# A change to a kernel

A Trainium2 kernel in Tile for eight cores. Each change is traced through the code before it is run; then its result is given, and at the end why.

## The inputs

From the reference program:

~~~python
D_MODEL = 1024
BATCH = 1
SEQ = 256
DEPTH = 2
HEAD_DIM = 64
BRANCH_WIDTH = D_MODEL // 2
MIX_WIDTH = 2 * BRANCH_WIDTH
IN_WIDTH = 4 * MIX_WIDTH
N_HEADS_A = BRANCH_WIDTH // (2 * HEAD_DIM)
N_HEADS_B = BRANCH_WIDTH // HEAD_DIM
N_HEADS_C = BRANCH_WIDTH // HEAD_DIM
N_HEADS_D = BRANCH_WIDTH // HEAD_DIM
DIL_PAIRS = ((128, 1), (512, 4), (2048, 16))
MOBA_BLOCK = 256
MOBA_TOPK = 3
MOBA_CHUNK = 32
Q_BLOCK = 128
N_EVEN = (DEPTH + 1) // 2
N_ODD = DEPTH // 2
EPS = 1e-6
NEG_INF = -1e30
kernel_name = 'hybrid_diff_dilated_moba_stickbreak'
_drawn_inputs = setup_float32
def setup_float32(seed: int = 0) -> dict:
    key = jax.random.key(0)
    ks = jax.random.split(key, 15)
    f32 = jnp.float32
    def nrm(k, shape, sd):
        return jax.random.normal(k, shape, f32) * sd
    return {
        'x': nrm(ks[0], (BATCH, SEQ, D_MODEL), 1.0),
        'c': nrm(ks[1], (BATCH, D_MODEL), 1.0),
        'norm_w': 1.0 + nrm(ks[2], (DEPTH, D_MODEL), 0.02),
        'w_mod': nrm(ks[3], (DEPTH, D_MODEL, 3 * D_MODEL), 0.5 * D_MODEL ** -0.5),
        'b_mod': nrm(ks[4], (DEPTH, 3 * D_MODEL), 0.02),
        'w_in': nrm(ks[5], (DEPTH, D_MODEL, IN_WIDTH), D_MODEL ** -0.5),
        'w_out': nrm(ks[6], (DEPTH, MIX_WIDTH, D_MODEL), MIX_WIDTH ** -0.5),
        'a_q_norm': 1.0 + nrm(ks[7], (N_EVEN, HEAD_DIM), 0.02),
        'a_k_norm': 1.0 + nrm(ks[8], (N_EVEN, HEAD_DIM), 0.02),
        'a_lambda': nrm(ks[9], (N_EVEN, 4, HEAD_DIM), 0.1),
        'a_subln': 1.0 + nrm(ks[10], (N_EVEN, 2 * HEAD_DIM), 0.02),
        'b_q_norm': 1.0 + nrm(ks[11], (N_EVEN, HEAD_DIM), 0.02),
        'b_k_norm': 1.0 + nrm(ks[12], (N_EVEN, HEAD_DIM), 0.02),
        'c_q_norm': 1.0 + nrm(ks[13], (N_ODD, HEAD_DIM), 0.02),
        'c_k_norm': 1.0 + nrm(ks[14], (N_ODD, HEAD_DIM), 0.02),
    }
def setup_float32(seed=0):
    import zlib
    import numpy as np
    out = dict(_drawn_inputs(seed))
    spreads = {}
    factors = {'norm_w': 8.0,
     'b_mod': 3.503,
     'a_q_norm': 8.0,
     'a_k_norm': 8.0,
     'a_lambda': 8.0,
     'a_subln': 8.0,
     'b_q_norm': 8.0,
     'b_k_norm': 8.0,
     'c_q_norm': 8.0,
     'c_k_norm': 8.0}
    for name, (base, spread) in spreads.items():
        noise = np.random.default_rng([zlib.crc32(name.encode()), seed]).standard_normal(out[name].shape)
        drawn = base * np.exp(spread * noise) if base else spread * noise
        out[name] = __import__('jax').numpy.asarray(drawn.astype(out[name].dtype))
    for name, factor in factors.items():
        out[name] = (out[name] * factor).astype(out[name].dtype)
    return out
def setup_inputs():
    return {k: jnp.asarray(v).astype(jnp.bfloat16) for k, v in setup_float32(0).items()}
~~~

## The kernel

This version passes the check below.

~~~python
import math
import numpy as np
import ml_dtypes
from concourse import mybir
import concourse.bass as bass
F32 = mybir.dt.float32
BF = mybir.dt.bfloat16
FR = mybir.dt.float32r
H = mybir.dt.float16
ALU = mybir.AluOpType
AF = mybir.ActivationFunctionType
AX = mybir.AxisListType
ALL = [list(range(8))]
EPS = 1e-6
NEG = -1e30
def input_shard_spec():
    every = ("core_a", "core_b", "hbm")
    return {
        "w_mod": (None, None, every),
        "b_mod": (None, every),
        "w_out": (None, None, every),
    }
class _Op:
    def __init__(self, eng, fn, reads, writes, cost, tail):
        self.eng, self.fn, self.reads, self.writes, self.cost, self.tail = eng, fn, reads, writes, cost, tail
        self.deps, self.users, self.ins, self.start, self.end, self.rank, self.fills, self.boost, self.local, self.anchor = set(), [], None, None, None, 0.0, 0, 0.0, 0.0, None
        self.ring = None
        self.banks = ()
class _Planner:
    def __init__(self, nc, filler):
        self.nc, self.filler, self.ops, self.last, self.keys = nc, filler, [], {}, {}
        self.holds, self.pe_end = [], 0.0
        self.lns, self.tanh_after = [], None
    def after_last(self, chain, op):
        if chain in self.last:
            op.deps.add(self.last[chain])
        self.last[chain] = op
    def hold_begin(self):
        self.holds.append([len(self.ops), None])
    def hold_end(self):
        self.holds[-1][1] = len(self.ops)
    @staticmethod
    def region(ap):
        size = {"float32": 4, "float32r": 4, "int32": 4}.get(str(ap.dtype).split(".")[-1], 2)
        dims = list(ap.ap)
        step = abs(dims[0][0]) or 1
        lo = hi = ap.offset % step if dims[0][0] else 0
        for st, n in dims[1:]:
            d = st * (n - 1)
            lo, hi = lo + min(d, 0), hi + max(d, 0)
        p0 = ap.offset // step if dims[0][0] else 0
        return (str(ap.tensor.name), lo * size, (hi + 1) * size, p0, p0 + dims[0][1], "PSUM" in str(ap.space))
    def add(self, eng, fn, reads, writes, cost, tail, chain=None, deps=()):
        op = _Op(eng, fn, [self.region(a) for a in reads], [self.region(a) for a in writes], cost, tail)
        for kind, regs in (("r", op.reads), ("w", op.writes)):
            for g in regs:
                for other, okind, og in self.keys.get(g[0], ()):
                    if kind == "r" and okind == "r":
                        continue
                    over = g[1] < og[2] and og[1] < g[2] and g[3] < og[4] and og[3] < g[4]
                    bank = g[5] and (other.eng == "PE") != (eng == "PE")
                    if (over or bank) and other is not op and not {eng, other.eng} <= {"DMAQ", "SP"}:
                        op.deps.add(other)
        for kind, regs in (("r", op.reads), ("w", op.writes)):
            for g in regs:
                self.keys.setdefault(g[0], []).append((op, kind, g))
        for g in op.writes:
            if g[5] and eng == "PE":
                if g[0] in self.last:
                    op.deps.add(self.last[g[0]])
                self.last[g[0]] = op
        op.deps.update(deps)
        op.wide = any(not g[5] and g[0].startswith(WIDE) for g in op.reads)
        op.banks = {g[0] for g in op.reads + op.writes if g[5]}
        if chain is not None:
            if chain in self.last:
                op.deps.add(self.last[chain])
            self.last[chain] = op
        self.ops.append(op)
        return op
    def plan(self, lat):
        for op in self.ops:
            op.edges = [(d, d.tail + lat(d, op)) for d in op.deps]
            for d, w in op.edges:
                d.users.append((op, w))
        for op in reversed(self.ops):
            op.guess = max(45.0, 0.55 * op.cost) if op.eng == "PE" else op.cost
            op.rank = op.guess + max((w + u.rank for u, w in op.users), default=op.tail) + op.boost
            if op.anchor is not None:
                op.rank = op.anchor
        for i, op in enumerate(self.ops):
            op.rank += op.local + SHIFT.get(i, 0)
        free, left = {}, {op: len(op.deps) for op in self.ops}
        ready = {}
        for op in self.ops:
            if not left[op]:
                ready.setdefault(op.eng, []).append((0.0, op))
        order = []
        todo = dict.fromkeys(self.ops)
        held = [set(self.ops[a:b]) for a, b in self.holds]
        begun, h0 = [False] * len(held), [len(h) for h in held]
        clock, turn, stale, banks = _Clock(), {}, True, {}
        while any(ready.values()):
            if stale:
                for op in todo:
                    t = free.get(op.eng, 0.0)
                    for d, w in op.edges:
                        e = d.end + w
                        if e > t:
                            t = e
                    op.start, op.end = t, t + op.guess
                stale = False
            best = None
            for eng, lst in ready.items():
                if not lst:
                    continue
                if eng in ("ACT", "DVE"):
                    lst = [(max([t] + [banks[b][1] + 140.0 for b in o.banks if b in banks and banks[b][0] != eng]), o) for t, o in lst]
                t0 = max(free.get(eng, 0.0), min(t for t, _ in lst))
                if eng == "DMAQ":
                    first = min(lst, key=lambda e: e[0])[1]
                    op = min((e for e in lst if e[0] <= t0 and (e[1].ring or e[1] is first)),
                             key=lambda e: (turn.get(e[1].ring, -1), e[0]))[1]
                else:
                    op = max((o for t, o in lst if t <= t0 + 20), key=lambda o: o.rank)
                t = max(t0, next(t for t, o in lst if o is op))
                if best is None or t < best[0] - 60 or t < best[0] + 60 and op.rank > best[2].rank:
                    best = (t, eng, op)
            t, eng, op = best
            if eng != "DMAQ":
                late = [u for u in todo if u.eng == eng and t + 20 < u.start < t + op.guess and u.rank > op.rank]
                if late:
                    u = max(late, key=lambda o: o.rank)
                    if u.start + u.guess + op.rank < t + op.guess + u.rank:
                        fits = [(w, o) for w, o in ready[eng] if max(t, w) + o.guess <= u.start]
                        if fits:
                            w, op = max(fits, key=lambda e: e[1].rank)
                            t = max(t, w)
                        else:
                            free[eng] = u.start
                            continue
            ready[eng] = [e for e in ready[eng] if e[1] is not op]
            del todo[op]
            stale = True
            if eng == "PE":
                for i, h in enumerate(held):
                    begun[i] = begun[i] or op in h
                    h.discard(op)
                since = self.pe_end
                t, op.cost, op.fills = clock.run(since, t, op, t - since > (GAP if t > 9000 else 200) and not any(begun[i] and h0[i] for i in range(len(held))))
                h0 = [len(h) for h in held]
                self.pe_end = t + op.cost
            op.start, op.end = t, t + op.cost
            if eng == "DMAQ":
                turn[op.ring] = t
            free[eng] = op.end
            if eng in ("ACT", "DVE"):
                for b in op.banks:
                    banks[b] = (eng, op.end)
            order.append(op)
            for u, _ in op.users:
                left[u] -= 1
                if not left[u]:
                    ready.setdefault(u.eng, []).append((max(d.end + w for d, w in u.edges), u))
        self.order = order
        for op in order:
            for _ in range(op.fills):
                self.filler()
            op.ins = op.fn()
        return order
GAP = 600
SHIFT = {}
WIDE = ("idr", "onesr", "qT_", "hT", "sqx", "oj", "sqa", "rr", "rs2")
class _Clock:
    TICK, BUSY, START = 3413.3, 3200, 8700
    def __init__(self):
        self.cols = {}
    def rate(self, k):
        if self.cols.get(k - 1, 0) < self.BUSY:
            return 0.834
        return 0.417 if self.cols.get(k - 2, 0) < self.BUSY else 0.513
    def step(self, t, n):
        k = int((t + self.START) // self.TICK)
        self.cols[k] = self.cols.get(k, 0) + n
        return n * self.rate(k)
    def run(self, t, start, op, free):
        fills = 0
        while free and start - t > 100:
            k = int((t + self.START) // self.TICK)
            if t + 512 * self.rate(k) > start - 60:
                break
            if self.cols.get(k, 0) >= self.BUSY:
                t = (k + 1) * self.TICK - self.START
                continue
            t += self.step(t, 512)
            fills += 1
        n = op.cost
        return start, max(110.0 if n <= 16 and op.wide else 30.0 if n <= 16 else 26.0, self.step(start, n) + 3), fills
class _Engine:
    def __init__(self, planner, eng, real):
        self._p, self._e, self._r = planner, eng, real
    def __getattr__(self, name):
        real = getattr(self._r, name)
        def call(*args, **kw):
            aps = [a for a in list(args) + list(kw.values()) if hasattr(a, "ap") and hasattr(a, "tensor")]
            out = kw.get("out", args[0] if args else None)
            acc = [kw["accum_out"]] if kw.get("accum_out") is not None else []
            if name == "tensor_tensor_reduce":
                acc = [args[-1]]
            writes = [out] + acc
            reads = [a for a in aps if not any(a is w for w in writes)]
            if name == "matmul" and not kw.get("start", True):
                reads = reads + [out]
            cost = _cost(self._e, name, out, reads, bool(acc))
            op = self._p.add(self._e, lambda: real(*args, **kw), reads, writes, cost, 0.0)
            if AF.Ln in args:
                self._p.lns.append(op)
            if AF.Tanh in args and self._p.tanh_after is not None:
                op.deps.add(self._p.tanh_after)
            return op
        return call
def _cost(eng, name, out, reads, acc):
    n = max([math.prod(a.shape[1:]) for a in [out] + reads if a.shape[0] == out.shape[0]] or [1])
    aps = sum(n > 4 * math.prod(a.shape[1:]) for a in reads)
    psum = any("PSUM" in str(a.space) for a in [out] + reads)
    four = any("32" in str(a.dtype) for a in [out] + reads if 4 * math.prod(a.shape[1:]) >= n)
    if eng == "PE":
        return math.prod(out.shape[1:])
    if eng == "DVE":
        if name == "tensor_tensor_scan":
            return 50 + 2.1 * n
        if name in ("tensor_tensor", "tensor_reduce", "tensor_tensor_reduce", "scalar_tensor_tensor") or psum:
            return 66 + 1.04 * n + 63 * (aps if name not in ("tensor_tensor", "tensor_reduce") else 0)
        return 66 + (0.6 if four else 0.3) * n + 63 * aps
    if eng == "ACT":
        return (55 if psum else 95) + 0.85 * n + 93 * max(0, len(reads) - 1)
    return (505 if n < 2 else 664 if n == 2 else 983) if name == "tensor_tensor" and n <= 8 else 120 + (2.2 if name == "tensor_tensor" else 0.95) * n
def _tables():
    q = np.arange(256)[:, None]
    k = np.arange(256)[None, :]
    dist = (q - k).astype(np.float64)
    cnt = ((dist >= 0) & (dist <= 128)).astype(int)
    cnt += ((dist >= 0) & (dist % 4 == 0)).astype(int)
    cnt += ((dist >= 0) & (dist % 16 == 0)).astype(int)
    lc = np.where(cnt > 0, np.log(np.maximum(cnt, 1)), 0.0)
    tab = np.zeros((8, 128, 1408), np.float64)
    cst = np.zeros((8, 128, 24), np.float32)
    for r in range(8):
        for m in range(2):
            if r < 4:
                s = 2.0 ** (-2 * (r + 1))
                t = np.where(dist >= 0, -s * dist, NEG)
            else:
                s = 2.0 ** -(2 * (r - 4) + m + 1)
                t = np.where(cnt > 0, lc - s * dist, NEG)
            hi = t.astype(ml_dtypes.bfloat16).astype(np.float64)
            lo = np.where(t > NEG / 2, t - hi, 0.0)
            tab[r, :, m * 512 : m * 512 + 256] = hi[128:]
            tab[r, :, m * 512 + 256 : m * 512 + 512] = lo[128:]
        s = 2.0 ** -(r + 1)
        tab[r, :, 1024:1280] = np.where(dist >= 0, -s * dist, NEG)[128:]
        tab[r, :, 1280:1408] = np.where(dist > 0, 0.0, NEG)[:128, :128]
        c = cst[r]
        a = r < 4
        c[:, 0:2] = [1.0, 1.0] if a else [1.0, 0.0]
        c[:, 2:4] = [0.0, 0.0] if a else [0.0, 1.0]
        c[:, 4] = -1.0 if a else 0.0
        c[:, 5] = 0.8 if a else 0.0
        c[:, 6] = 0.0 if a else 1.0
        c[:, 7] = -0.5 if a else 0.0
        c[:, 8] = 0.125 if a else 0.0
        c[:, 9] = 0.0 if a else 0.125
        c[:, 16 + r] = 1.0
    return tab.astype(ml_dtypes.bfloat16), cst
def kernel(tc, ins, outs):
    nc = tc.nc
    tab_np, cst_np = _tables()
    tab_d = nc.inline_tensor(tab_np, name="postab")
    cst_d = nc.inline_tensor(cst_np, name="corecst")
    ET = mybir.EngineType
    with tc.sbuf_pool(name="sb", bufs=1) as sb, tc.psum_pool(name="psum", bufs=1) as pp:
        with tc.manual_schedule(engines={ET.PE, ET.Activation, ET.DVE, ET.SP, ET.Pool}):
            _body(tc, ins, outs, nc, tab_d, cst_d, sb, pp)
def _body(tc, ins, outs, nc, tab_d, cst_d, sb, pp):
    x_in = ins["x"][0]
    xs = [sb.tile([128, 1024], BF, name=f"xs{t}") for t in range(2)]
    wm = [sb.tile([128, 8, 384], BF, name=f"wm{l}") for l in range(2)]
    wsrc = [ins["w_mod"][l].rearrange("(p k) n -> p k n", p=128) for l in range(2)]
    c_sb = sb.tile([128, 8], BF, name="c_sb")
    c_in = ins["c"][0].rearrange("(p k) -> p k", p=128)
    halves = (slice(0, 3), slice(3, 8))
    early = [nc.sync.dma_start(out=wm[0][:, h], in_=wsrc[0][:, h]) for h in halves]
    early.append(nc.sync.dma_start(out=xs[0][:], in_=x_in[0:128, :]))
    pid = nc.sync.partition_id()
    nc.scalar.preload_act_table_set("natural_log_exp_and_others")
    ztile = sb.tile([128, 512], BF, name="ztile")
    nc.vector.memset(ztile[:], 0.0)
    BK = [pp.tile([128, 512], F32, name=f"bank{i}") for i in range(8)]
    def tl(shape, dt, name):
        return sb.tile(shape, dt, name=name)
    pl = _Planner(nc, lambda: nc.tensor.matmul(BK[4][:], lhsT=ztile[:, 0:128], rhs=ztile[:], start=True, stop=True))
    V, S, G, T = (_Engine(pl, e, r) for e, r in (("DVE", nc.vector), ("ACT", nc.scalar), ("POOL", nc.gpsimd), ("PE", nc.tensor)))
    def dma(out, in_, ns, via="SP", gate=None, done=None):
        real = {"SP": nc.sync, "ACT": nc.scalar, "POOL": nc.gpsimd}[via]
        def issue():
            if done is not None:
                return done
            d = real.dma_start(out=out, in_=in_)
            if gate is not None:
                tc.add_manual_dep(
                    d.ins, gate.ins.ins.name,
                    mybir.DependencyInfo(mybir.DependencyClass.Sync, mybir.DependencyReason.DATA), reason="load order",
                )
            return d
        sbuf_in = "DRAM" not in str(in_.space)
        op = pl.add(via, issue, [in_] if sbuf_in else [], [] if sbuf_in else [out], 500.0 if via == "POOL" else 60.0, 0.0, chain=via,
                    deps=() if gate is None else (gate,))
        pl.add("DMAQ", lambda: None, [], [] if sbuf_in else [out], float(ns), 900.0, deps=(op,)).ring = via
        return op
    def lat(d, u):
        if u.eng == "DMAQ":
            return {"POOL": 480.0, "ACT": 1150.0}.get(d.eng, 1050.0)
        if d.eng == "DMAQ":
            return 0.0
        if d.eng == u.eng:
            return {"PE": 0.0, "SP": 0.0, "POOL": 60.0}.get(d.eng, 140.0)
        if d.eng == "PE":
            return 200.0
        slow = 110.0 if u.eng == "PE" and u.wide else 0.0
        return slow + {("DVE", "PE"): 180.0, ("ACT", "PE"): 240.0, ("POOL", "DVE"): 80.0}.get((d.eng, u.eng), 140.0)
    def gather(cc, sem, dst, src, ns, how="R p f -> S p R f", anchor=None):
        def send():
            cc[0].remote_dma_broadcast_einops(dst, src, remote_sem=cc[0].sems[sem], repeat=how)
            return cc[0].wait_inc(cc[0].sems[sem], 16, acquire=[dst])
        op = pl.add("POOL", send, [src], [dst], 90.0, 0.0, deps=(cc_open[0],))
        cc_open.append(op)
        pl.add("DMAQ", lambda: None, [], [dst], float(ns), 360.0, deps=(op,)).anchor = anchor
    cc_open = []
    def open_cc(outs_, sems):
        held = []
        def enter():
            m = tc.collective(replica_groups=ALL, shared_outs=outs_, sems=sems)
            held.extend([m.__enter__(), m])
        cc_open[:] = [pl.add("POOL", enter, [], [], 60.0, 0.0, chain="cc")]
        return held
    def close_cc(held):
        pl.add("POOL", lambda: held[1].__exit__(None, None, None), [], [], 10.0, 0.0, chain="cc",
               deps=tuple(cc_open))
    bm = tl([1, 2, 384], BF, "bm")
    cst = tl([128, 24], F32, "cst")
    wb0 = tl([128, 8, 512], BF, "wb0")
    tab0 = tl([128, 2, 2, 256], BF, "tab0")
    tab1 = tl([128, 384], BF, "tab1")
    stg = tl([16, 128], BF, "stg")
    stn = tl([16, 128], BF, "stn")
    alam = tl([128, 4, 64], BF, "alam")
    tsrc = tab_d[:].rearrange("r p n -> p r n")
    xo = tl([128, 2, 128], BF, "xo")
    wob = [tl([128, 8, 128], BF, f"wob{l}") for l in range(2)]
    wb1 = tl([128, 8, 8, 64], BF, "wb1")
    src1 = ins["w_in"][1].rearrange("(k p) (t n) -> p k t n", p=128, t=8)
    def load_w0(k, gate=None):
        src = ins["w_in"][0][k * 128 : (k + 1) * 128, :].rearrange("p (t n) -> p t n", t=8)
        dma(wb0[:, k, :].rearrange("p (t c) -> p t c", t=4),
            src[:, bass.ds((pid // 4) * 4, 4), bass.ds((pid % 4) * 128, 128)], 728, gate=gate)
    dma(c_sb[:], c_in, 56, via="ACT")
    dma(bm[:], ins["b_mod"][:, :].unsqueeze(0), 5, via="ACT")
    for h in range(2):
        dma(wm[0][:, halves[h]], wsrc[0][:, halves[h]], (880, 1470)[h], done=early[h])
    dma(xs[0][:], x_in[0:128, :], 761, done=early[2])
    dma(xs[1][:], x_in[128:256, :], 761)
    dma(cst[:], cst_d[:].rearrange("r p n -> p r n")[:, bass.ds(pid, 1), :], 68)
    for k in range(2):
        load_w0(k)
    idf = tl([128, 128], F32, "idf")
    idr = tl([128, 128], FR, "idr")
    idb = tl([128, 128], BF, "idb")
    idh = tl([128, 128], H, "idh")
    onesr = tl([128, 128], FR, "onesr")
    onesf = tl([128, 128], F32, "onesf")
    one2 = tl([1, 2], BF, "one2")
    epsc = tl([128, 1], F32, "epsc")
    mhalf = tl([128, 4], F32, "mhalf")
    G.memset(idf[:], 1.0)
    G.affine_select(idf[:], idf[:], [[-1, 128]], ALU.is_equal, 0.0, base=0, channel_multiplier=1)
    V.memset(stg[:], 0.0)
    dma(stn[:], ins["norm_w"].rearrange("l (t p) -> (l t) p", p=128), 23, via="POOL")
    for i, n in enumerate(["a_q_norm", "a_k_norm", "b_q_norm", "b_k_norm", "c_q_norm", "c_k_norm"]):
        dma(stg[i : 1 + i, :].rearrange("p (a b) -> p a b", a=2), ins[n][0:1, :].unsqueeze(1).to_broadcast([1, 2, 64]),
            1, via="POOL")
    dma(stg[6:7, :], ins["a_subln"][0:1, :], 1, via="POOL")
    dma(alam[:], ins["a_lambda"][0].partition_broadcast(128), 182, via="POOL")
    V.memset(epsc[:], EPS)
    kvm = tl([128, 2], F32, "kvm")
    V.memset(kvm[:], 0.0)
    V.memset(one2[:], 0.0)
    V.memset(one2[:, 0:1], 1.0)
    V.memset(mhalf[:], -0.5)
    V.tensor_copy(idh[:], idf[:])
    V.tensor_copy(idb[:], idf[:])
    V.tensor_copy(idr[:], idf[:])
    V.memset(onesf[:], 1.0)
    V.tensor_copy(onesr[:], onesf[:])
    VV = [tl([128, 4, 64], H, f"VV{t}") for t in range(2)]
    VC = [v[:, 0:2, :].rearrange("p a b -> p (a b)") for v in VV]
    VD = [v[:, 2:4, :].rearrange("p a b -> p (a b)") for v in VV]
    In = [tl([128, 257], F32, f"In{t}") for t in range(2)]
    qTC, kTC, qTD, kTD = (tl([128, 256], H, n) for n in ("qTC", "kTC", "qTD", "kTD"))
    qd_, qc_ = ([tl([128, 3, 64], H, f"{n}{t}") for t in range(2)] for n in ("qd", "qc"))
    for z in (qTC, kTC, qTD, kTD):
        V.memset(z[64:128, :], 0.0)
    for z in qd_ + qc_:
        V.memset(z[:, 2, :], 0.0)
    for t in range(2):
        V.memset(VV[t][:, 1:3, :], 0.0)
        V.memset(In[t][:, 128 * (t + 1) : 128 * (t + 1) + 1], 1.0)
    cc_ = tl([128, 8, 2], BF, "cc_")
    cf = tl([128, 8], F32, "cf")
    cm = tl([128, 8], F32, "cm")
    ce = tl([128, 8], F32, "ce")
    V.tensor_scalar(cm[:], c_sb[:], -80.0, None, ALU.max)
    S.activation(ce[:], cm[:], AF.Exp, scale=-1.0)
    S.activation(ce[:], ce[:], AF.Ln, bias=1.0)
    S.activation(ce[:], ce[:], AF.Exp, scale=-1.0)
    V.tensor_tensor(cf[:], c_sb[:], ce[:], ALU.mult)
    V.tensor_copy(cc_[:, :, 0], cf[:])
    V.tensor_tensor(cc_[:, :, 1], cf[:], cc_[:, :, 0], ALU.subtract)
    def modulation(l, bank):
        for h in range(2):
            for j in range(3):
                o = bank[:, 6 * h + 2 * j : 6 * h + 2 * j + 2]
                if h == 0:
                    T.matmul(o, lhsT=bm[0:1, l, j * 128 : (j + 1) * 128], rhs=one2[:], start=True, stop=False)
                for k in range(8)[halves[h]]:
                    T.matmul(o, lhsT=wm[l][:, k, j * 128 : (j + 1) * 128], rhs=cc_[:, k, :], start=k == 3, stop=k in (2, 7))
        mo = tl([128, 3], F32, f"mo{l}")
        return mo, V.tensor_reduce(mo[:], bank[:, 0:12].rearrange("p (h j b) -> p j h b", h=2, j=3), AX.XY, ALU.add)
    xT = [BK[i] for i in (5, 6, 7, 2)]
    def turn_x(t):
        junk = tl([128, 1024], F32, f"junk{t}")
        ss = tl([128, 2], F32, f"ss{t}")
        S.activation(junk[:, 0:512], xs[t][:, 0:512], AF.Square, accum_out=ss[:, 0:1])
        V.tensor_tensor_reduce(junk[:, 512:], xs[t][:, 512:], xs[t][:, 512:], 1.0, 0.0, ALU.mult, ALU.add, ss[:, 1:2])
        V.tensor_tensor(ss[:, 0:1], ss[:, 0:1], ss[:, 1:2], ALU.add)
        rs = tl([128, 1], F32, f"rs{t}")
        S.activation(rs[:], ss[:, 0:1], AF.Ln, scale=1.0 / 1024, bias=epsc[:])
        S.activation(rs[:], rs[:], AF.Exp, scale=-0.5)
        dx = tl([128, 128], H, f"dx{t}")
        V.tensor_scalar(dx[:], idh[:], rs[:], None, ALU.mult).boost = 2000.0 * (1 - t)
        for k in range(8):
            T.matmul(xT[k // 2][:, (k % 2) * 256 + t * 128 : (k % 2) * 256 + (t + 1) * 128],
                     lhsT=xs[t][:, k * 128 : (k + 1) * 128], rhs=dx[:], start=True, stop=True)
    ma = [tl([128, 8, 3], F32, f"ma{l}") for l in range(2)]
    modall = [ma[l][:].rearrange("p r j -> p (r j)") for l in range(2)]
    mo0, mo0_i = modulation(0, BK[3])
    c0 = open_cc([ma[0][:]], 1)
    gather(c0, 0, ma[0][:], mo0[:], 34, anchor=37300.0)
    close_cc(c0)
    turn_x(0)
    for k in range(2, 8):
        load_w0(k, gate=mo0_i if k == 2 else None)
    dma(tab0[:].rearrange("p a b c -> p (a b c)"), tsrc[:, bass.ds(pid, 1), 0:1024], 761)
    for h in range(2):
        dma(wm[1][:, 4 * h : 4 * h + 4], wsrc[1][:, 4 * h : 4 * h + 4], 1192)
    dma(xo[:], x_in.rearrange("(t p) n -> p t n", p=128)[:, :, bass.ds(pid * 128, 128)], 364)
    dma(wob[0][:], ins["w_out"][0].rearrange("(k p) n -> p k n", p=128), 1456)
    types = list(enumerate([0, 4, 1, 5, 2, 6, 3, 7]))
    for j, ty in types[:2]:
        dma(wb1[:, j, :, :], src1[:, :, ty, bass.ds(pid * 64, 64)], 728)
    turn_x(1)
    sp_ = BK[3][:, 64:128]
    T.matmul(sp_[:, 0:16], lhsT=stn[:], rhs=idb[0:16, 0:16], start=True, stop=True)
    nwt = tl([128, 16], F32, "nwt")
    V.tensor_copy(nwt[:], sp_[:, 0:16])
    nw = [nwt[:, 0:8], nwt[:, 8:16]]
    A = [tl([128, 8], F32, f"A{l}") for l in range(2)]
    V.scalar_tensor_tensor(A[0][:], modall[0][:, 8:16], 1.0, nw[0], ALU.add, ALU.mult)
    T.matmul(sp_[:, 16:32], lhsT=stg[:], rhs=idb[0:16, 0:16], start=True, stop=True)
    sv = tl([128, 16], F32, "sv")
    V.tensor_copy(sv[:], sp_[:, 16:32])
    wr0 = [tl([128, 512], FR, f"wr0{k}") for k in range(8)]
    for k in range(8):
        (S.copy, V.tensor_copy, S.copy, G.tensor_copy, V.tensor_copy, S.copy, G.tensor_copy, V.tensor_copy)[k](
            wr0[k][:], wb0[:, k, :])
    hT0 = [tl([128, 256], FR, f"hT{k}") for k in range(8)]
    P0 = [BK[0], BK[1]]
    for k in range(8):
        src = xT[k // 2][:, (k % 2) * 256 : (k % 2) * 256 + 256]
        if k // 2 % 2 == 0:
            V.tensor_scalar(hT0[k][:], src, A[0][:, k : k + 1], modall[0][:, k : k + 1], ALU.mult, ALU.add)
        else:
            S.activation(hT0[k][:], src, AF.Identity, scale=A[0][:, k : k + 1], bias=modall[0][:, k : k + 1])
    for k, t in [(k, t) for h in range(2) for t in range(2) for k in range(2 * h, 2 * h + 2)] + [
        (k, t) for k in range(4, 8) for t in range(2)]:
        pl.after_last("proj", T.matmul(P0[t][:], lhsT=hT0[k][:, t * 128 : (t + 1) * 128], rhs=wr0[k][:], start=k == 0, stop=k == 7))
    def fold_gate(l, bank, gate, w):
        d = tl([128, 128], FR, f"dgt{l}")
        V.tensor_scalar(d[:], idf[:], gate, None, ALU.mult)
        T.matmul(bank[:, 0:128], lhsT=onesr[:], rhs=d[:], start=True, stop=True)
        gb = tl([128, 128], F32, f"gb{l}")
        S.copy(gb[:], bank[:, 0:128])
        for k in range(8):
            G.tensor_tensor(w[:, k, :], wob[l][:, k, :], gb[:], ALU.mult)
    wo = [tl([128, 8, 128], H, f"wo{l}") for l in range(2)]
    og = tl([128, 1], F32, "og")
    ogj = tl([128, 8], F32, "ogj")
    V.tensor_tensor(ogj[:], modall[0][:, 16:24], cst[:, 16:24], ALU.mult)
    V.tensor_reduce(og[:], ogj[:], AX.X, ALU.add)
    pl.hold_begin()
    fold_gate(0, BK[4], og[:], wo[0])
    pl.hold_end()
    kv0 = tl([128, 1], F32, "kv0")
    kv1 = tl([128, 1], F32, "kv1")
    kt = tl([128, 3], F32, "kt")
    wrc = tl([128, 1], F32, "wrc")
    lp = tl([128, 2, 64], F32, "lp")
    ls = tl([128, 2], F32, "ls")
    lam = tl([128, 1], F32, "lam")
    c1 = tl([128, 2], F32, "c1")
    V.tensor_tensor(kt[:], sv[:, 0:6:2], sv[:, 1:6:2], ALU.mult)
    V.tensor_tensor(lp[:], alam[:, 0:4:2, :], alam[:, 1:4:2, :], ALU.mult)
    V.tensor_reduce(ls[:], lp[:], AX.X, ALU.add)
    S.activation(ls[:], ls[:], AF.Exp)
    V.tensor_tensor(kv0[:], kt[:, 0:1], cst[:, 8:9], ALU.mult)
    V.scalar_tensor_tensor(kv0[:], kt[:, 1:2], cst[:, 9:10], kv0[:], ALU.mult, ALU.add)
    for m in range(2):
        V.tensor_copy(kvm[m * 64 : m * 64 + 64, m : m + 1], kv0[m * 64 : m * 64 + 64])
    V.tensor_scalar(kv1[:], kt[:, 2:3], 0.125, None, ALU.mult)
    V.tensor_scalar(wrc[:], sv[:, 6:7], cst[:, 5:6], cst[:, 6:7], ALU.mult, ALU.add)
    V.tensor_tensor(lam[:], ls[:, 0:1], ls[:, 1:2], ALU.subtract)
    V.tensor_scalar(lam[:], lam[:], 0.8 - 0.6 * math.exp(0.0), cst[:, 4:5], ALU.add, ALU.mult)
    V.tensor_scalar(c1[:], cst[:, 2:4], lam[:], None, ALU.add)
    yT = [tl([128, 128], H, f"yT{t}") for t in range(2)]
    yall = [tl([128, 8, 128], H, f"yall{t}") for t in range(2)]
    hx = [tl([128, 128], H, f"hx{t}") for t in range(2)]
    h1 = [tl([128, 8, 128], H, f"h1{t}") for t in range(2)]
    sqo = [tl([1, 128], FR, f"sqo{t}") for t in range(2)]
    sqa = [tl([8, 128], FR, f"sqa{t}") for t in range(2)]
    qT = tl([128, 256], FR, "qT")
    kT = [tl([128, 256], FR, f"qT_k{m}") for m in range(2)]
    Vm = [[tl([128, 128], H, f"Vm{m}{t}") for t in range(2)] for m in range(2)]
    c0 = open_cc([ma[1][:], yall[0][:], yall[1][:], h1[0][:], h1[1][:], sqa[0][:], sqa[1][:]], 7)
    pl.hold_begin()
    mo1, mo1_i = modulation(1, BK[4])
    pl.hold_end()
    gather(c0, 0, ma[1][:], mo1[:], 34, anchor=25400.0)
    for j, ty in types[2:]:
        dma(wb1[:, j, :, :], src1[:, :, ty, bass.ds(pid * 64, 64)], 728, gate=mo1_i if j == 4 else None)
    dma(tab1[:], tsrc[:, bass.ds(pid, 1), 1024:1408], 273)
    def layer0(t):
        P = P0[t]
        a, b, c = ((BK[2], BK[3], BK[3]), (BK[5], BK[6], BK[7]))[t]
        nk, nb = 128 * (t + 1), t + 1
        tt = slice(t * 128, (t + 1) * 128)
        S_ = [b[:, 0:nk], a[:, 256:384] if t == 0 else c[:, 0:nk]]
        sq = tl([128, 256], F32, f"sq{t}")
        s4 = tl([128, 4], F32, f"s4{t}")
        f4 = tl([128, 4], F32, f"f4{t}")
        S.activation(sq[:], P[:, 0:256], AF.Square)
        V.tensor_reduce(s4[:], sq[:].rearrange("p (a b) -> p a b", a=4), AX.X, ALU.add)
        S.activation(f4[:], s4[:], AF.Ln, scale=1.0 / 64, bias=epsc[:])
        S.activation(f4[:], f4[:], AF.Exp, scale=-0.5)
        qn = tl([128, 4, 64], FR, f"qn{t}")
        V.tensor_tensor(qn[:], P[:, 0:256].rearrange("p (a b) -> p a b", a=4),
                        f4[:].unsqueeze(2).to_broadcast([128, 4, 64]), ALU.mult)
        qf = qn[:].rearrange("p a b -> p (a b)")
        T.matmul(a[:, 128:256], lhsT=qf[:, 128:256], rhs=idr[:], start=True, stop=True)
        T.matmul(P[:, 0:128], lhsT=qf[:, 0:128], rhs=idr[:], start=True, stop=True)
        for m in range(2):
            S.activation(kT[m][:, tt], a[:, 128:256], AF.Copy, scale=kvm[:, m : m + 1])
        V.tensor_copy(qT[:, tt], P[:, 0:128])
        for m in range(2):
            for i in range(2):
                T.matmul(S_[m], lhsT=idb[:], rhs=tab0[:, m, i, 256 - nk : 256], start=i == 0, stop=False)
            T.matmul(S_[m], lhsT=qT[:, tt], rhs=kT[m][:, 0:nk], start=False, stop=True)
        ps_ = []
        for m in range(2):
            mx = tl([128, 1], F32, f"mx{m}{t}")
            V.tensor_reduce(mx[:], S_[m], AX.X, ALU.max, negate=True)
            p_ = tl([128, 256], H, f"p{m}{t}")
            l_ = tl([128, 1], F32, f"l{m}{t}")
            S.activation(p_[:, 0:nk], S_[m], AF.Exp, bias=mx[:], accum_out=l_[:])
            V.reciprocal(l_[:], l_[:])
            dg = tl([128, 128], H, f"dg{m}{t}")
            V.tensor_scalar(dg[:], idh[:], l_[:], None, ALU.mult)
            ps_.append((p_, dg))
        v_ = tl([128, 128], F32, f"v{t}")
        V.tensor_copy(v_[:], P[:, 256:384])
        for m, cm_ in enumerate([cst[:, 0:2], c1[:]]):
            G.tensor_tensor(Vm[m][t][:].rearrange("p (a b) -> p a b", a=2), v_[:].rearrange("p (a b) -> p a b", a=2),
                            cm_.unsqueeze(2).to_broadcast([128, 2, 64]), ALU.mult)
        gc = tl([128, 128], F32, f"gc{t}")
        ge = tl([128, 128], F32, f"ge{t}")
        V.tensor_scalar(gc[:], P[:, 384:512], -80.0, None, ALU.max)
        S.activation(ge[:], gc[:], AF.Exp, scale=-1.0)
        S.activation(ge[:], ge[:], AF.Ln, bias=1.0)
        S.activation(ge[:], ge[:], AF.Exp, scale=-1.0)
        gs = tl([128, 128], H, f"gs0{t}")
        sgT = tl([128, 128], F32, f"sg0{t}")
        G.tensor_tensor(gs[:], gc[:], ge[:], ALU.mult)
        T.matmul(P[:, 128:256], lhsT=gs[:], rhs=idh[:], start=True, stop=True)
        S.activation(sgT[:], P[:, 128:256], AF.Copy, scale=wrc[:])
        pTs = [tl([128, nb, 128], H, f"pTs{m}{t}") for m in range(2)]
        pT = [b[:, 0:128], a[:, 128:256]] if t == 0 else [a[:, 0:nk], b[:, 0:nk]]
        for m in range(2):
            for kb in range(nb):
                T.matmul(pT[m][:, kb * 128 : (kb + 1) * 128], lhsT=ps_[m][0][:, kb * 128 : (kb + 1) * 128],
                         rhs=ps_[m][1][:], start=True, stop=True)
        for m in range(2):
            (V.tensor_copy, S.copy)[m](pTs[m][:].rearrange("p a b -> p (a b)"), pT[m])
        O = c[:, 256:384] if t == 0 else c[:, 0:128]
        n_ = 0
        for m in range(2):
            for kb in range(nb):
                T.matmul(O, lhsT=Vm[m][kb][:], rhs=pTs[m][:, kb, :], start=n_ == 0, stop=n_ == 2 * nb - 1)
                n_ += 1
        oj = tl([128, 128], FR, f"oj{t}")
        rT = tl([128, 128], F32, f"rT{t}")
        tT = tl([128, 128], F32, f"tT{t}")
        S.activation(oj[:], O, AF.Square)
        T.matmul(a[:, 0:128], lhsT=onesr[:], rhs=oj[:], start=True, stop=True)
        V.tensor_tensor(tT[:], O, sgT[:], ALU.mult)
        S.activation(rT[:], a[:, 0:128], AF.Ln, scale=1.0 / 128, bias=epsc[:])
        S.activation(rT[:], rT[:], AF.Exp, scale=cst[:, 7:8])
        V.tensor_tensor(yT[t][:], tT[:], rT[:], ALU.mult)
        gather(c0, 1 + t, yall[t][:], yT[t][:], 728, anchor=23200.0 - 3000.0 * t)
    layer0(0)
    layer0(1)
    B1 = tl([128, 8], H, "B1")
    V.tensor_copy(B1[:], modall[1][:, 0:8])
    pl.hold_begin()
    for h in range(2):
        for k in range(8):
            T.matmul(BK[4][:, h * 256 : h * 256 + 256], lhsT=B1[:, k : k + 1].to_broadcast([128, 128]),
                     rhs=wb1[:, 4 * h : 4 * h + 4, k, :], start=k == 0, stop=k == 7)
    BW = tl([128, 512], H, "BW")
    S.copy(BW[:], BK[4][:])
    pl.hold_end()
    V.scalar_tensor_tensor(A[1][:], modall[1][:, 8:16], 1.0, nw[1], ALU.add, ALU.mult)
    own = tl([128, 2], F32, "own")
    oj8 = tl([128, 2, 8], F32, "oj8")
    for i, v_ in enumerate([A[1][:], modall[1][:, 16:24]]):
        V.tensor_tensor(oj8[:, i, :], v_, cst[:, 16:24], ALU.mult)
    V.tensor_reduce(own[:], oj8[:], AX.X, ALU.add)
    x1T = tl([128, 256], FR, "x1T")
    hx_i, x1_i = None, []
    for t in range(2):
        Z = P0[t]
        tt = slice(t * 128, (t + 1) * 128)
        T.matmul(Z[:, 0:128], lhsT=xo[:, t, :], rhs=idb[:], start=True, stop=False)
        for k in range(8):
            T.matmul(Z[:, 0:128], lhsT=wo[0][:, k, :], rhs=yall[t][:, k, :], start=False, stop=k == 7)
        hx_i = V.tensor_scalar(hx[t][:], Z[:, 0:128], own[:, 0:1], None, ALU.mult)
        hx_i.boost = 1000.0
        gather(c0, 3 + t, h1[t][:], hx[t][:], 728, anchor=16100.0)
        sqx = tl([128, 128], FR, f"sqx{t}")
        S.activation(sqx[:], Z[:, 0:128], AF.Square)
        Q = BK[2 + 3 * t]
        T.matmul(Q[0:2, 0:128], lhsT=onesr[:, 0:2], rhs=sqx[:], start=True, stop=True).local = 3000.0
        so_i = V.tensor_copy(sqo[t][:], Q[0:1, 0:128])
        gather(c0, 5 + t, sqa[t][:], sqo[t][:], 23, "R p f -> S (R p) f", anchor=14150.0)
        x1_i.append(S.copy(x1T[:, tt], Z[:, 0:128]))
    close_cc(c0)
    for h in range(2):
        dma(wob[1][h * 64 : h * 64 + 64], ins["w_out"][1][h * 512 : h * 512 + 512].rearrange("(k p) n -> p k n", p=64), 728,
            gate=so_i if h == 0 else None)
    fold_gate(1, BK[6], own[:, 1:2], wo[1])
    y1T = [tl([128, 128], H, f"y1T{t}") for t in range(2)]
    y1all = [tl([128, 8, 128], H, f"y1all{t}") for t in range(2)]
    xr = [tl([128, 128], BF, f"xr{t}") for t in range(2)]
    xall = [tl([128, 8, 128], BF, f"xall{t}") for t in range(2)]
    mc = [tl([128, 1], F32, f"mc{t}") for t in range(2)]
    rs2 = [tl([128, 1], F32, f"rs2{t}") for t in range(2)]
    warm = tl([2, 1], F32, "warm")
    ds = [tl([128, 128], H, f"ds{t}") for t in range(2)]
    P1 = [BK[0], BK[1]]
    for t in range(2):
        rrp = BK[3 + 3 * t]
        T.matmul(rrp[:, 128:130], lhsT=sqa[t][:], rhs=onesr[0:8, 0:2], start=True, stop=True)
        V.tensor_scalar(mc[t][:], rrp[:, 128:129], 1.0 / 1024, EPS, ALU.mult, ALU.add)
        G.tensor_tensor(rs2[t][:], mc[t][:], mhalf[:, 0:1], ALU.pow)
        G.tensor_scalar(ds[t][:], idh[:], mc[t][:], rs2[t][:], ALU.mult, ALU.mult).cost = 421.0
    V.memset(warm[:], 0.0)
    warm_i = S.activation(warm[:], warm[:], AF.Tanh)
    warm_i.cost = 1400.0
    warm_i.deps.update(pl.lns)
    warm_i.deps.add(x1_i[1])
    pl.tanh_after = warm_i
    PV = [P1[0][:, 256:512], BK[4][:, 256:512]]
    for k in range(8):
        T.matmul(P1[0][:], lhsT=h1[0][:, k, :], rhs=wb1[:, :, k, :], start=k == 0, stop=False).local = 2000.0
    T.matmul(P1[0][:], lhsT=ds[0][:], rhs=BW[:], start=False, stop=True).local = 2000.0
    for k in range(8):
        T.matmul(P1[1][:, 0:256], lhsT=h1[1][:, k, :], rhs=wb1[:, 0:4, k, :], start=k == 0, stop=k == 7)
    for k in range(8):
        T.matmul(PV[1], lhsT=h1[1][:, k, :], rhs=wb1[:, 4:8, k, :], start=k == 0, stop=False)
    T.matmul(PV[1], lhsT=ds[1][:], rhs=BW[:, 256:512], start=False, stop=True)
    c0 = open_cc([y1all[0][:], y1all[1][:], xall[0][:], xall[1][:]], 5)
    def layer1(t):
        P = P1[t]
        a, b, c = ((BK[2], BK[3], BK[2]), (BK[5], BK[6], BK[7]))[t]
        nk, nb = 128 * (t + 1), t + 1
        tt = slice(t * 128, (t + 1) * 128)
        rst = rs2[t][:]
        Pv = P[:, 0:256].rearrange("p (a b c) -> p a b c", a=2, b=2)
        Bv = BW[:, 0:256].rearrange("p (a b c) -> p a b c", a=2, b=2)
        qd, qc = qd_[t], qc_[t]
        if t == 0:
            S.activation(qd[:, 0:2, :], Pv[:, :, 1, :], AF.Copy, scale=rst)
        else:
            V.scalar_tensor_tensor(qd[:, 0:2, :], Pv[:, :, 1, :], rst, Bv[:, :, 1, :], ALU.mult, ALU.add)
        qr = tl([128, 2, 64], F32, f"qr{t}")
        if t == 1:
            V.scalar_tensor_tensor(qr[:], Pv[:, :, 0, :], rst, Bv[:, :, 0, :], ALU.mult, ALU.add)
        for i in range(2):
            T.matmul(a[:, i * 128 : (i + 1) * 128], lhsT=qd[:, i : i + 2, :].rearrange("p a b -> p (a b)"), rhs=idh[:], start=True, stop=True)
        S.activation(qTD[0:64, tt], a[0:64, 0:128], AF.Copy, scale=0.0625)
        S.copy(kTD[0:64, tt], a[0:64, 128:256])
        T.matmul(b[:, 0:nk], lhsT=qTD[:, tt], rhs=kTD[:, 0:nk], start=True, stop=False)
        T.matmul(b[:, nk - 128 : nk], lhsT=idb[:], rhs=tab1[:, 256:384], start=False, stop=True)
        sq = tl([128, 2, 64], F32, f"sqC{t}")
        s2 = tl([128, 2], F32, f"s2{t}")
        f2 = tl([128, 2], F32, f"f2{t}")
        for i in range(2):
            if t == 0:
                S.activation(sq[:, i, :], Pv[:, i, 0, :], AF.Square, scale=rst, accum_out=s2[:, i : i + 1])
            else:
                S.activation(sq[:, i, :], qr[:, i, :], AF.Square, accum_out=s2[:, i : i + 1])
        V.tensor_scalar(s2[:], s2[:], 1.0 / 64, EPS, ALU.mult, ALU.add)
        G.tensor_tensor(f2[:], s2[:], mhalf[:, 0:2], ALU.pow)
        fb = f2[:].unsqueeze(2).to_broadcast([128, 2, 64])
        if t == 0:
            V.scalar_tensor_tensor(qc[:, 0:2, :], Pv[:, :, 0, :], rst, fb, ALU.mult, ALU.mult)
        else:
            V.tensor_tensor(qc[:, 0:2, :], qr[:], fb, ALU.mult)
        th = tl([128, 256], F32, f"th{t}")
        S.activation(th[:, 0:nk], b[:, 0:nk], AF.Tanh)
        V.tensor_scalar(th[:, 0:nk], th[:, 0:nk], -0.5, 0.5, ALU.mult, ALU.add)
        V.tensor_tensor_scan(In[t][:, 0:nk][:, ::-1], th[:, 0:nk][:, ::-1], th[:, 0:nk][:, ::-1], 1.0, ALU.mult, ALU.bypass)
        aw = tl([128, 256], H, f"aw{t}")
        V.tensor_tensor(aw[:, 0:nk], In[t][:, 1 : nk + 1], In[t][:, 0:nk], ALU.subtract)
        for i in range(2):
            T.matmul(c[:, 256 + i * 128 : 256 + (i + 1) * 128], lhsT=qc[:, i : i + 2, :].rearrange("p a b -> p (a b)"), rhs=idh[:], start=True, stop=True)
        V.tensor_copy(qTC[0:64, tt], c[0:64, 256:384])
        S.activation(kTC[0:64, tt], c[0:64, 384:512], AF.Copy, scale=kv1[0:64, :])
        T.matmul(a[:, 0:nk], lhsT=idb[:], rhs=tab1[:, 256 - nk : 256], start=True, stop=False)
        T.matmul(a[:, 0:nk], lhsT=qTC[:, tt], rhs=kTC[:, 0:nk], start=False, stop=True)
        mx = tl([128, 1], F32, f"mxc{t}")
        V.tensor_reduce(mx[:], a[:, 0:nk], AX.X, ALU.max, negate=True)
        p_ = tl([128, 256], H, f"pc{t}")
        l_ = tl([128, 1], F32, f"lc{t}")
        S.activation(p_[:, 0:nk], a[:, 0:nk], AF.Exp, bias=mx[:], accum_out=l_[:])
        V.reciprocal(l_[:], l_[:])
        dg = tl([128, 128], H, f"dgc{t}")
        V.tensor_scalar(dg[:], idh[:], l_[:], None, ALU.mult)
        S.activation(VV[t][:, 0:4:3, :], PV[t][:, 0:128].rearrange("p (a b) -> p a b", a=2), AF.Copy, scale=rst)
        gt = tl([128, 128], F32, f"gt{t}")
        gq = tl([128, 128], H, f"gq{t}")
        gm = tl([128, 128], H, f"gm{t}")
        S.activation(gq[:], PV[t][:, 128:256], AF.Copy, scale=rst)
        S.activation(gt[:], gq[:], AF.Tanh, scale=0.5)
        G.tensor_tensor(gm[:], gt[:], gq[:], ALU.mult)
        sgT = tl([128, 128], F32, f"sgT{t}")
        pTs = [tl([128, nb, 128], H, f"pTc{m}{t}") for m in range(2)]
        for kb in range(nb):
            T.matmul(b[:, kb * 128 : (kb + 1) * 128], lhsT=aw[:, kb * 128 : (kb + 1) * 128], rhs=idh[:], start=True, stop=True)
        T.matmul(b[:, 384:512], lhsT=gq[:], rhs=idh[:], start=True, stop=False)
        T.matmul(b[:, 384:512], lhsT=gm[:], rhs=idh[:], start=False, stop=True)
        S.copy(pTs[1][:].rearrange("p a b -> p (a b)"), b[:, 0:nk])
        S.activation(sgT[:], b[:, 384:512], AF.Copy, scale=0.5)
        for kb in range(nb):
            T.matmul(c[:, kb * 128 : (kb + 1) * 128], lhsT=p_[:, kb * 128 : (kb + 1) * 128], rhs=dg[:], start=True, stop=True)
        V.tensor_copy(pTs[0][:].rearrange("p a b -> p (a b)"), c[:, 0:nk])
        n_ = 0
        for m, Vx in ((1, VD), (0, VC)):
            for kb in range(nb):
                T.matmul(P[:, 0:128], lhsT=Vx[kb], rhs=pTs[m][:, kb, :], start=n_ == 0, stop=n_ == 2 * nb - 1)
                n_ += 1
        V.tensor_tensor(y1T[t][:], P[:, 0:128], sgT[:], ALU.mult)
        gather(c0, t, y1all[t][:], y1T[t][:], 728)
    layer1(0)
    layer1(1)
    for t in range(2):
        Z = BK[2 + 3 * t]
        T.matmul(Z[:, 0:128], lhsT=x1T[:, t * 128 : (t + 1) * 128], rhs=idr[:], start=True, stop=False)
        for k in range(8):
            T.matmul(Z[:, 0:128], lhsT=y1all[t][:, k, :], rhs=wo[1][:, k, :], start=False, stop=k == 7)
        xr_i = V.tensor_copy(xr[t][:], Z[:, 0:128])
        if t == 0:
            gather(c0, 2, xall[0][:], xr[0][:], 728)
    for i in range(2):
        gather(c0, 3 + i, xall[1][i * 64 : i * 64 + 64], xr[1][i * 64 : i * 64 + 64, :], 364)
    close_cc(c0)
    dma(outs[0][0, 0:128, :], xall[0][:].rearrange("p r f -> p (r f)"), 761, gate=xr_i)
    for i in range(2):
        dma(outs[0][0, 128 + i * 64 : 192 + i * 64, :], xall[1][i * 64 : i * 64 + 64].rearrange("p r f -> p (r f)"), 380)
    pl.plan(lat)
~~~

## The check

Each version is built for the chip and then run in the instruction-level simulator with its race detector on. The run must end, and the outputs must be finite and agree with the reference within bounds. A version can fail by a data race, a semaphore race, a deadlock, NaN or inf, wrong values, a read of memory that it has not written, or a refusal by the build. The simulator fills memory that was never written with NaN and refuses most reads of bytes that still belong to an earlier tile. Tile gives a tile its slot at its first write; tiles of one tag take their slots in the order in which the code first writes them, while other ready work may be reordered; a deadlock over slots is found when the kernel is built.

## Change 1, to the kernel above

~~~diff
--- before.py
+++ after.py
@@ -556,8 +556,8 @@
         sq = tl([128, 256], F32, f"sq{t}")
         s4 = tl([128, 4], F32, f"s4{t}")
         f4 = tl([128, 4], F32, f"f4{t}")
-        S.activation(sq[:], P[:, 0:256], AF.Square)
-        V.tensor_reduce(s4[:], sq[:].rearrange("p (a b) -> p a b", a=4), AX.X, ALU.add)
+        for i in range(4):
+            S.activation(sq[:, i * 64 : i * 64 + 64], P[:, i * 64 : i * 64 + 64], AF.Square, accum_out=s4[:, i : i + 1])
         S.activation(f4[:], s4[:], AF.Ln, scale=1.0 / 64, bias=epsc[:])
         S.activation(f4[:], f4[:], AF.Exp, scale=-0.5)
         qn = tl([128, 4, 64], FR, f"qn{t}")
@@ -593,11 +593,10 @@
         ge = tl([128, 128], F32, f"ge{t}")
         V.tensor_scalar(gc[:], P[:, 384:512], -80.0, None, ALU.max)
         S.activation(ge[:], gc[:], AF.Exp, scale=-1.0)
-        S.activation(ge[:], ge[:], AF.Ln, bias=1.0)
-        S.activation(ge[:], ge[:], AF.Exp, scale=-1.0)
+        G.tensor_scalar(ge[:], ge[:], 1.0, None, ALU.add)
         gs = tl([128, 128], H, f"gs0{t}")
         sgT = tl([128, 128], F32, f"sg0{t}")
-        G.tensor_tensor(gs[:], gc[:], ge[:], ALU.mult)
+        G.tensor_tensor(gs[:], gc[:], ge[:], ALU.divide)
         T.matmul(P[:, 128:256], lhsT=gs[:], rhs=idh[:], start=True, stop=True)
         S.activation(sgT[:], P[:, 128:256], AF.Copy, scale=wrc[:])
         pTs = [tl([128, nb, 128], H, f"pTs{m}{t}") for m in range(2)]
~~~

### Trace

1. The hunks in order.
 - Hunk 1 (layer0): one ACT Square over P[:, 0:256] plus a DVE reduce into s4 become four ACT Squares over 64 columns each, with `accum_out=s4[:, i : i + 1]`. Buffers: sq{t}, s4{t}, banks 0 and 1.
 - Hunk 2 (layer0): the ACT Ln and Exp on ge become `G.tensor_scalar(ge[:], ge[:], 1.0, None, ALU.add)`, and the gs product becomes a Pool `ALU.divide` of gc by ge. Buffers: gc{t}, ge{t}, gs0{t}, all SBUF.

2. Hunk 1, shapes. For i=0 the slice is 0:64, for i=1 64:128, for i=3 192:256; out and in are [128,64], the accumulator [128,1]. Together they cover 256 columns, and s4 columns 0..3 match the grouping of `rearrange("p (a b) -> p a b", a=4)`. Every s4 column is written before `S.activation(f4[:], s4[:], AF.Ln, ...)`. The same form with accum_out stands in turn_x and layer1.

3. Does each accum_out start from zero, or does it carry from the preceding activation? Layer1 runs two consecutive Squares with separate accumulators, `accum_out=s2[:, i : i + 1]`, and needs separate sums to be right; turn_x and the softmax do too. The value per column is therefore the sum over its own 64 elements.

4. Is s4 ordered from the four Squares to the Ln? `writes = [out] + acc` registers the s4 region; `region` gives bytes 4i to 4i+4, and the Ln reads 0 to 16, so four deps arise. Those deps order the planner's list; the semaphores come from the scheduling layer under `tc.manual_schedule`, which tracks the real access patterns. The ACT-to-ACT read after an accumulator write already occurs: `ss[:, 0:1]` goes through DVE, but ACT-to-ACT chains such as ge Exp to Ln are the same kind of dependency. The last Square's accumulator is read by the next ACT instruction; the Trainium skill's Vector page says such a read is stale without a semaphore, so a tracked wait is needed. Tile derives RAW dependencies by access history and emits those waits, accum output being an output of the instruction.

5. PSUM: do the Squares collide with another engine on bank 0 or 1? They read P as before. Later `V.tensor_copy(v_[:], P[:, 256:384])` and `V.tensor_scalar(gc[:], P[:, 384:512], ...)` run on DVE in the same bank; read against read gets no planner dependency. The planner spaces ACT and DVE with `banks[b][1] + 140.0`, only as estimated timing. The skill's PSUM page counts read against read as a collision, but Tile serializes same-bank pairs of two engines within a tensor, and the BK tile is one tensor. The old Square had the same exposure; four reads lie under the same tracker.

6. WAR: `T.matmul(P[:, 0:128], ...)` overwrites P after the Squares. Regions overlap for i=0,1, and `bank` adds the dep for i=2,3, since PE differs from ACT. Closed.

7. Hunk 2, Pool operands. gc is [128,128] F32, ge F32, gs H, all from `tl`, so SBUF; no PSUM. `G.tensor_scalar` is used already on `ds[t]` with two ops; here the second scalar is None with op ALU.add, the form `V.tensor_scalar(..., None, ALU.max)` uses. Immediate 1.0 is legal.

8. Is ALU.divide legal on Pool tensor_tensor? The passing code uses `ALU.pow` in `G.tensor_tensor`, so Pool takes non-trivial ALU ops there. The Trainium skill does not list Pool's ops; no printed line refuses divide.

9. Values. Previously ge = exp(-ln(1+e^-g)), the sigmoid; gs = g·sigmoid. Now ge = 1+e^-g and gs = g/(1+e^-g), identical. Extremes: gc ≥ -80 gives e^80 ≈ 5.5e34, finite in fp32; g/ge ≈ -1.4e-33, which becomes 0 in fp16. Large g gives 1+0, so g itself. No division by zero, as ge ≥ 1.

10. In-place ge on Pool: elementwise, same addresses. The divide follows on Pool; the planner has the RAW dep at 60 ns, which only orders its list, and Tile emits the wait for it, as in step 4. ACT Exp to Pool crosses engines and is tracked. gs to matmul is unchanged.

11. Removed work: `pl.lns` loses two Ln entries. `warm_i.deps.update(pl.lns)` holds the Tanh warm-up behind Ln; the removed Exps were never in that list, and `warm_i.deps.add(x1_i[1])` puts it after x1 copy, downstream of all of layer0. No table-set change is left behind: Ln and Exp remain in the same set.

12. Does the new plan alter collective order or deadlock? `send` issues on Pool: `gather` for yall needs yT, which needs sgT, which needs gs; Pool order follows `order`, topologically sorted from deps. No cycle arises from two Pool ops. `SHIFT` is empty, so op indices do not matter.

13. Weighing: riskiest is the Pool divide, whose support rests on the neighbouring `ALU.pow` use; next the back-to-back s4 accumulation, closed by the matching s2 loop in layer1. No fault is established; the forecast is a pass.

Verdict before the run: it passes the check (chance of passing: 83 in 100).

### Result

The version was refused by the build.

~~~text
AssertionError: tensor_tensor on nc.gpsimd: divide with in0 dt.float32, in1 dt.float32 and out dt.float16 has no Pool-engine datapath: with a floating-point out the Pool engine runs only pow, or add, subtract and mult on floating-point inputs (neuron-cc: NCC_IBIR766 "the Pool engine only supports pow/add/subtract/mult for float TensorTensor", or NCC_IXCG966 / NCC_IXCG083 when in0 is a 32- or 64-bit integer); use nc.vector.tensor_tensor
~~~

## Trying a fix

The message names a `tensor_tensor` on `nc.gpsimd` with op divide, in0 and in1 float32 and out float16. That is the changed line `G.tensor_tensor(gs[:], gc[:], ge[:], ALU.divide)`: gc and ge are F32, gs is H. With a floating-point output the Pool engine runs only pow, add, subtract and mult. Step 8 of the trace inferred divide from the existing `ALU.pow`, but pow is one of the four and divide is not. The other printed `G.tensor_tensor` calls use mult or pow. A repair has to supply gc / (1 + exp(-gc)) without a Pool divide. `V.reciprocal` already runs on F32 tiles such as `l_`, so it can invert ge on the Vector engine; the original Pool product then gives gs. The four Squares, the Pool add and the removal of the Ln and second Exp all stay.

~~~diff
--- before.py
+++ after.py
@@ -597,5 +597,6 @@
         gs = tl([128, 128], H, f"gs0{t}")
         sgT = tl([128, 128], F32, f"sg0{t}")
-        G.tensor_tensor(gs[:], gc[:], ge[:], ALU.divide)
+        V.reciprocal(ge[:], ge[:])
+        G.tensor_tensor(gs[:], gc[:], ge[:], ALU.mult)
         T.matmul(P[:, 128:256], lhsT=gs[:], rhs=idh[:], start=True, stop=True)
         S.activation(sgT[:], P[:, 128:256], AF.Copy, scale=wrc[:])
~~~

The Pool now gets the float mult that the passing version ran, and the reciprocal is a form already used. Since ge is 1 + exp(-gc), it lies between 1 and about 5.5e34, so its reciprocal is finite and normal in float32. No tile is added, and each in-place step on ge is tracked. The remaining risks are the single-op `G.tensor_scalar` add, which the first refusal may have hidden, and the altered instruction order; both look small. Chance of passing: 88 in 100.

The patched version passed the check.

The run confirms that the build accepts the Vector reciprocal, the Pool mult and the single-op Pool add, and that the outputs agree within bounds; the patched version was not run on a chip. The patch cures the fault. It gives up the Pool divide, adding a Vector instruction and a Pool to Vector to Pool crossing in each gate. No other printed line needs the same repair.

## Why change 1 failed

The rule comes from the build's message and goes by engine, operation and the dtypes of the inputs and output, so neither shapes nor values could have saved the line. `_Engine` only records the call; the builder checks it later through `op.ins = op.fn()`, and planner dependencies have no say in it. Before the change the `AF.Ln` and `AF.Exp` activations left the sigmoid in `ge`, so the Pool had only a product to form.

On a chip. The build refuses this version, so no program exists and nothing reaches a chip.

The trace in hindsight. Step 8 went wrong. It reasoned that the passing code uses `ALU.pow` in `G.tensor_tensor`, "so Pool takes non-trivial ALU ops there", and that "no printed line refuses divide". One permitted operation was taken as evidence for another, and silence as permission. The printed kernel gave a warning: its Pool tensor_tensor calls use only `ALU.mult` and `ALU.pow`, its softmax reciprocals go to `V.reciprocal`, and its gate reciprocal is formed by the `AF.Ln` and `AF.Exp` activations. That is a hint, not a proof; the exact list appears in the message. Step 13 did name the divide as riskiest, yet still forecast a pass.

Step 4 has a smaller slip: it offers `ss[:, 0:1]` as a precedent in the same sentence that says it goes through DVE, so it shows nothing about an ACT-to-ACT accumulator read. Step 11 overstates when it puts `x1_i[1]` downstream of all of layer0: that copy reads `P0[1]`, which needs `yall[1]` and so layer0(1) and the `kT` and `Vm` parts of layer0(0), but not layer0(0)'s own gate, which feeds only `yT[0]`. The refusal does not turn on either. Step 9's algebra holds, and the patched version keeps that form of the gate, with a reciprocal and a product in place of the quotient.

To carry over. When a change gives a Pool tensor_tensor a new ALU operation, check that operation against Pool's own permitted list for the output dtype: with a floating-point out, pow, or add, subtract and mult on float inputs. Another operation working on the same call, such as pow, does not show that divide does.
